# A change to a kernel

A Trainium2 kernel in Tile. Each change is traced through the code before it is run; then its result is given, and at the end why.

## The inputs

From the reference program:

~~~python
D_MODEL = 1024
BATCH = 1
SEQ = 512
DEPTH = 2
N_MIXERS = 2
N_GLA = (DEPTH + 1) // 2
N_MLA = DEPTH // 2
EPS = 1e-6
GLA_HEADS = 4
GLA_DK = D_MODEL // 2 // GLA_HEADS
GLA_DV = D_MODEL // GLA_HEADS
GLA_GATE_RANK = 16
GLA_TAU = 16.0
GLA_CHUNK = 64
MLA_HEADS = 8
MLA_NOPE = 128
MLA_ROPE = 64
MLA_VDIM = 128
MLA_Q_RANK = 384
MLA_KV_RANK = 256
ROPE_THETA = 10000.0
Q_BLOCK = 128
D_FF = -(-8 * D_MODEL // (3 * 256)) * 256
DEPTH_2 = 1
POOL_WIDTH = D_MODEL // 2
POOL_GROUPS = 4
POOL_GROUP_WIDTH = POOL_WIDTH // POOL_GROUPS
POOL_WINDOWS = (2, 4, 8, 16)
CONV_WIDTH = D_MODEL // 2
CONV_KERNEL = 31
N_BRANCHES = 2
IN_WIDTH = POOL_WIDTH + 2 * CONV_WIDTH + N_BRANCHES * D_MODEL
PEER_HEADS = 8
PEER_KEY_DIM = 256
PEER_HALF_DIM = PEER_KEY_DIM // 2
N_KEYS = 128
N_EXPERTS = N_KEYS * N_KEYS
PEER_TOPK_HALF = 16
PEER_TOPK = 16
PEER_CHUNK = 128
N_MOD = 6
_drawn_inputs = setup_inputs
def setup_inputs(seed=0):
    out = dict(first_inputs(seed))
    for name, value in second_inputs(seed + 1).items():
        if name != "x":
            out[name + "_2"] = value
    return out
def setup_inputs(seed=0):
    import zlib
    import numpy as np
    out = dict(_drawn_inputs(seed))
    spreads = {}
    factors = {'norm_mix': 2.87,
     'norm_ffn': 2.754,
     'gla_g_out': 4.477,
     'mla_g_q': 8.0,
     'mla_g_kv': 8.0,
     'final_norm': 2.723,
     'ada_b_2': 5.742,
     'norm1_g_2': 4.989,
     'b_in_2': 34.98,
     'pool_scale_2': 6.468,
     'dw_bias_2': 64.0,
     'conv_ln_g_2': 46.677,
     'conv_ln_b_2': 64.0,
     'norm2_g_2': 19.119}
    for name, (base, spread) in spreads.items():
        noise = np.random.default_rng([zlib.crc32(name.encode()), seed]).standard_normal(out[name].shape)
        drawn = base * np.exp(spread * noise) if base else spread * noise
        out[name] = __import__('jax').numpy.asarray(drawn.astype(out[name].dtype))
    for name, factor in factors.items():
        out[name] = (out[name] * factor).astype(out[name].dtype)
    return out
~~~

## The kernel

This version passes the check below. Parts that the changes do not touch are left out, as marked.

~~~python
from contextlib import ExitStack
from itertools import chain
import numpy as np
import concourse.bass as bass
import concourse.tile as tile
from concourse import mybir
from concourse._compat import with_exitstack
F32 = mybir.dt.float32
F32R = mybir.dt.float32r
I32 = mybir.dt.int32
U32 = mybir.dt.uint32
U8 = mybir.dt.uint8
# ... lines 13 to 16 left out
P = 128
S = 512
D = 1024
KD = 8
NT = 4
# ... lines 22 to 25 left out
HU = UB * P // 2
HS = S // 2
GLA_H = 4
MLA_H = 8
# ... lines 30 to 32 left out
PH = 8
GJ = 8
RAW = 2
AHEAD = 1500
JG = 8
NC1 = 48
NC2 = 52
TS = 16
GTOK = 128
TD = S - GTOK
# ... lines 43 to 51 stand in the diff
ST = (3, 2, 2)
N0 = 3
SPILL = [NA // 2 + (2 * i + 1) * (P // 2 - NA // 2) // (2 * NSP) for i in range(NSP)]
ACT_OB = 2
POOL_LO = ("w_query_2",)
MAGIC = 12582912.0
def _r(a):
    return np.arange(a, a + P)
def _blocks():
    seq = []
    def mat(name, layer, rows, cols):
        for k in range(rows):
            seq.append((name, layer, k, cols))
# ... lines 65 to 69 left out
    for h in range(GLA_H):
        cols += [_r(h * P), _r(512 + h * P)]
    for k in range(KD):
        for c in cols[:M0]:
            seq.append(("gla_w_in", 0, k, c))
    for c in cols[M0:]:
        mat("gla_w_in", 0, KD, c)
    for half in range(2):
        for k in range(KD):
            for c in range(4):
                seq.append(("gla_w_in", 0, k, _r(1024 + half * 512 + c * P)))
        for n in range(4):
            mat("gla_w_in", 0, KD, _r(2048 + (half * 4 + n) * P))
    for n in range(8):
        if n == KD - 2:
            align(2 * KD)
        mat("gla_w_out", 0, KD, _r(n * P))
    def ffn(layer):
        for half in range(2):
            for i in range(half * 11, half * 11 + 11):
                mat("ffn_w_in", layer, KD, _r(i * P))
                mat("ffn_w_in", layer, KD, _r(DFF + i * P))
            for n in range(8):
                if half and n == KD - 2:
                    align(22)
                for k in range(half * 11, half * 11 + 11):
                    seq.append(("ffn_w_out", layer, k, _r(n * P)))
    ffn(0)
    for n in (3, 4, 0, 1, 2):
        mat("mla_w_in", 0, KD, _r(n * P))
# ... lines 100 to 107 stand in the diff
            for c in range(4):
                seq.append(("mla_w_kv_up", 0, k, _r((half * 4 + c) * 256 + P)))
    for j in range(4):
        a = 2 * j * 192 + P + 2 * np.arange(32)
        b = a + 192
# ... lines 113 to 118 stand in the diff
            align(2 * KD)
        mat("mla_w_out", 0, KD, _r(n * P))
    ffn(1)
    for n in range(4, 12):
        mat("w_in_2", 0, KD, _r(n * P))
    for n in range(4):
        mat("w_in_2", 0, KD, _r(n * P))
    for n in range(12, 28):
        mat("w_in_2", 0, KD, _r(n * P))
    for g in range(4):
        seq.append(("pool_w_2", g, 0, _r(0)))
    for n in range(8):
        mat("pool_up_2", 0, 4, _r(n * P))
    for n in range(8):
        mat("conv_out_2", 0, 4, _r(n * P))
    for n in range(8):
        if n == KD - 2:
            align(2 * KD)
        mat("w_out_2", 0, KD, _r(n * P))
    for n in range(16):
        mat("w_query_2", 0, KD, _r(n * P))
# ... lines 140 to 156 left out
C_ID, C_IO, C_CM, C_PR, C_FR, C_SG = 0, 128, 256, 384, 448, 449
NC_ = 450
@with_exitstack
def block_kernel(ctx, tc, x_in, ada0, wst, vec, cst, gmask, smask, pos, ada1, ada2, wgate, keys, ust, uex, vex, out):
    nc = tc.nc
    V, A_, T_, G_, SP = nc.vector, nc.scalar, nc.tensor, nc.gpsimd, nc.sync
    const = ctx.enter_context(tc.tile_pool(name="const", bufs=1))
    keep = ctx.enter_context(tc.tile_pool(name="keep", bufs=1))
    wp = ctx.enter_context(tc.tile_pool(name="wp", bufs=2))
    sm = ctx.enter_context(tc.tile_pool(name="sm", bufs=2))
    ps = ctx.enter_context(tc.tile_pool(name="ps", bufs=1, space=PSUM))
    main = ExitStack()
    mn = main.enter_context(tc.tile_pool(name="mn", bufs=1))
    dr = ctx.enter_context(tc.tile_pool(name="dr", bufs=1, space=DRAM))
    def bank(tag="mm"):
        return ps.tile([P, S], F32, tag=tag, bufs=4, name=tag)
    vt = const.tile([P, VOFF["dw_kernel_2"]], F32, name="vt")
    ct = const.tile([P, NC_], F32, name="ct")
    with tc.high_priority(3 * AHEAD):
        SP.dma_start(vt, vec[:, :VOFF["dw_kernel_2"]])
        SP.dma_start(ct, cst)
    ident = ct[:, C_ID:C_ID + P]
# ... lines 179 to 185 left out
    for i, w in enumerate((256, 384, 512, D)):
# ... lines 187 to 191 left out
    hh = [keep.tile([P, S], F32R, name=f"hh{k}") for k in range(KD)]
    hl = [keep.tile([P, S], F32R, name=f"hl{k}") for k in range(KD)]
    mods = [keep.tile([P, 48], F32, name=f"mod{l}") for l in range(3)]
    sca = keep.tile([P, 48], F32, name="sca")
    state = {"i": 0, "pre": [], "ahead": 0}
    def split(hi, lo, src, eng=None):
        state["split"] = (A_.copy(hi, src), (eng or V).tensor_sub(lo, src, hi.bitcast(F32)))
    def parts(raw, eng=None):
        w = []
        for i in range(2):
            hi = wp.tile([P, HU], F32R, tag="whi", bufs=4, name="whi")
            lo = wp.tile([P, HU], F32R, tag="wlo", bufs=4, name="wlo")
            split(hi, lo, raw[:, i * HU:(i + 1) * HU], eng)
            w.append((hi, lo))
# ... lines 206 to 210 left out
    def blk(name, n=1, eng=None):
        while SEQ[state["i"]][0] == "pad":
            state["i"] += 1
        i = state["i"]
        assert SEQ[i][0] == name, (SEQ[i], name)
        u, o = divmod(i, UB)
        assert o + n <= UB
        if state.get("u") != u:
            with tc.high_priority(state["ahead"]):
                raw = wp.tile([P, UB * P], F32, tag="raw", bufs=RAW, name="raw")
                SP.dma_start(raw, wst[u])
                state["w"] = parts(raw, G_ if name in POOL_LO else eng)
            state["u"] = u
        state["i"] = i + n
        return part(state["w"], o * P, n * P)
# ... lines 226 to 232 stand in the diff
        ws = [[blk(name, eng=G_) for _ in ah] for _ in range(count)]
        pre = [bank() for _ in range(count)]
        for half in range(2):
            cs = halves(half)
            for p, w in zip(pre, ws):
                for k, (wh, wl) in enumerate(w):
                    mm3(p[:, cs], wh, wl, ah[k][:, cs], al[k][:, cs], k == 0, k == len(ah) - 1)
        state["pre"] = pre
    def proj(name, ah, al, tag="mm"):
        if state["pre"]:
            return state["pre"].pop(0)
        p = bank(tag)
        n = len(ah)
        for k in range(n):
            wh, wl = blk(name)
            mm3(p, wh, wl, ah[k], al[k], k == 0, k == n - 1)
        return p
    def silu_c(name, l):
        s = sm.tile([P, KD], F32, name=f"sc{l}", bufs=1)
        A_.activation(s, vc(name, 0, KD), AF.Silu)
        return s
    def ada(l, w, sc, bias, pieces=range(6)):
        for p in pieces:
            acc = mn.tile([P, D], F32, tag="acc", bufs=1, name="acc")
            for k in range(KD):
                raw = mn.tile([P, D], F32, tag="araw", bufs=2, name="araw")
                SP.dma_start(raw, w[k * P:(k + 1) * P, p * D:(p + 1) * D])
                if k == 0:
                    V.tensor_scalar(acc, raw, sc[:, 0:1], None, op0=ALU.mult)
                else:
                    V.scalar_tensor_tensor(acc, raw, sc[:, k:k + 1], acc, op0=ALU.mult, op1=ALU.add)
                yield
            hi = mn.tile([P, D], F32R, tag="araw", bufs=2, name="ahi")
            lo = mn.tile([P, D], F32R, tag="araw", bufs=2, name="alo")
            split(hi, lo, acc, eng=G_)
            yield
            pm = bank("acc")
            for n in range(8):
                for i, a in enumerate((hi, lo)):
                    T_.matmul(pm[:, 2 * n:2 * n + 2], a[:, n * P:(n + 1) * P], ones_r, start=i == 0, stop=i == 1)
            V.tensor_add(mods[l][:, p * 8:(p + 1) * 8], pm[:, 0:16:2], bias[:, p * 8:(p + 1) * 8])
# ... lines 274 to 283 left out
        V.scalar_tensor_tensor(o, sc_, 1.0, g, op0=ALU.add, op1=ALU.mult)
        return o
    def small(name, tag, n, dt=F32):
        return sm.tile([P, NT], dt, tag=f"{name}{tag}", name=name)[:, :n]
# ... lines 288 to 290 left out
        V.tensor_single_scalar(i, v.bitcast(I32), 1, op=ALU.logical_shift_right)
# ... lines 292 to 298 left out
    def colsums(p, col, s, width):
        for c in range(s.shape[-1] // P):
            T_.matmul(p[:, col + c:col + c + 1], s[:, c * P:(c + 1) * P], inv[width], start=True, stop=True)
    def bcast(y):
        n = y.shape[-1]
        p = bank("acc")
        for c in range(n):
            T_.transpose(p[:, c * P:(c + 1) * P], y[:, c:c + 1].to_broadcast([P, P]), ident)
        return p[:, :n * P]
    class Sq:
# ... lines 309 to 311 left out
        def add(self, src, scale=None, half=None):
# ... lines 313 to 315 left out
            kw = {} if scale is None else {"scale": scale}
            state["sq"] = A_.activation(s, src[:, cs], AF.Square, **kw)
# ... lines 318 to 334 left out
        def mean(self, tag, half=None, eps=EPS):
# ... lines 336 to 338 left out
            if self.apart:
                V.reduce_sum(v, p[:, :(self.apart + 1) * NT].rearrange("p (i c) -> p c i", c=NT),
                             axis=mybir.AxisListType.X)
# ... lines 342 to 350 left out
                tt = mn.tile([P, S], F32, tag="tmp", bufs=2, name="tmp")
# ... lines 352 to 373 left out
    def output_norm(name, ah, al, gate, gain, shift, first, count=3):
# ... lines 375 to 384 left out
    with tc.tile_pool(name="st", bufs=1) as st, tc.high_priority(2 * AHEAD):
# ... lines 386 to 390 left out
        last = {}
# ... lines 392 to 420 left out
        def scaled(k):
            xr.append(st.tile([P, S], F32, tag="xr", bufs=3, name="xr"))
            then(V, "tensor_mul", xr[k], x[k], rs0)
        def normed(k):
            m = md[k]
            kw = dict(bias=m[:, 0:1], scale=m[:, 2:3])
# ... lines 427 to 479 left out
    with tc.tile_pool(name="gla", bufs=1) as gp:
        gm = gp.tile([P, 8, P], U8, name="gm")
        gi = mn.tile([P, 8, P], I32, tag="acc", bufs=1, name="gi")
        SP.dma_start(gi, gmask)
        G_.tensor_copy(gm, gi)
        smk = gp.tile([P, S], F32, tag="at", bufs=4, name="smk")
        SP.dma_start(smk, smask)
        wg = gp.tile([16, S], F32, tag="kn", bufs=3, name="wg")
# ... lines 488 to 498 left out
        glr = gp.tile([16, S], F32, tag="kn", bufs=3, name="glr")
# ... lines 500 to 508 left out
                m = gp.tile([P, S], F32, tag="vn", bufs=8, name="mz")
# ... lines 510 to 521 left out
        def intra(b, q, k):
            b4 = b.rearrange("p (c i) -> p c i", c=NT)
            last = b4[:, :, P - 1:P]
            qx = gp.tile([P, S], F32, tag="qi", bufs=3, name="qi")
# ... lines 526 to 533 left out
            a = gp.tile([P, S], F32, tag="at", bufs=4, name="at")
            G_.memset(a, 0.0)
            a4 = a.rearrange("p (c i) -> p c i", c=NT)
            for li, s in enumerate(LEVELS + (0,)):
                if li == KXL:
# ... lines 539 to 541 left out
                    kn = gp.tile([P, S], F32, tag="kn", bufs=3, name="kn")
# ... lines 543 to 570 left out
        def output(h, vn, sr, a, qx, kn, el):
            st = None
            po = [bank("acc"), bank("acc")]
# ... lines 574 to 602 left out
        def values():
            pv = [bank("mm") for _ in range(NT)]
            for k in range(KD):
                wh, wl = blk("gla_w_in", 4)
                for c in range(NT):
                    s = slice(c * P, (c + 1) * P)
                    T_.matmul(pv[c], hh[k][:, s], wh, start=k == 0, stop=False)
                    T_.matmul(pv[c], hl[k][:, s], wh, start=False, stop=False)
                    T_.matmul(pv[c], hh[k][:, s], wl, start=False, stop=k == KD - 1)
            out_ = []
            for c in range(NT):
                v_ = gp.tile([P, S], F32, tag="vn", bufs=8, name="vn")
                A_.copy(v_, pv[c])
                out_.append(v_)
            return out_
        qk, ins, vn, sr, og = {}, {}, {}, {}, []
        bs, n = gates()
        for what in GLA_ORDER.split():
            kind, h = what[0], int(what[1])
            if kind == "q":
                qk[h] = [first.pop(0) if first else qk_tile(i) for i in range(2)]
                step(3)
            elif kind == "i":
                ins[h] = intra(bs[h], *qk[h])
            elif kind == "v":
                vn[h] = values()
            elif kind == "r":
                p = proj("gla_w_in", hh, hl)
# ... lines 631 to 633 left out
            else:
                if h == 2:
                    for i, o in enumerate(og):
                        split(hh[i], hl[i], o)
                    og = []
                og += output(h, vn[h // 2], [sr[2 * h], sr[2 * h + 1]], *ins[h])
        rest()
        for i, o in enumerate(og):
            split(hh[4 + i], hl[4 + i], o)
        output_norm("gla_w_out", hh, hl, mods[0][:, 16:24], gains(0, 1, vc("norm_ffn", 0, KD)),
                    mods[0][:, 24:32], "ffn_w_in")
    def ffn(l, sqs, norm, first):
        gate = mods[l][:, 40:48]
        with tc.tile_pool(name=f"ffn{l}", bufs=1) as fp:
            for half in range(2):
                fh, fl = [], []
                for i in range(11):
                    p = proj("ffn_w_in", hh, hl)
                    s = fp.tile([P, S], F32, tag="s", bufs=2, name="s")
                    A_.activation(s, p, AF.Silu)
                    p = proj("ffn_w_in", hh, hl)
# ... lines 655 to 657 left out
                    split(a, c, s)
                    fh.append(a)
                    fl.append(c)
                    step(3)
                for n in range(KD - 2 * half):
                    residual(n, proj("ffn_w_out", fh, fl), gate)
                    if half:
                        for sq, scale in sqs:
                            sq.pool = sq.pool or fp
                            sq.add(x[n], scale=scale and scale(n))
            rest()
            tail("ffn_w_out", fh, fl, gate, sqs, norm)
            ahead(first, hh, hl)
    side["g"] = chain(ada(0, ada1[0], sc0, vc("ada_b", 0, 48), [5]), ada(1, ada1[1], sc0, vc("ada_b", 48, 48)))
    sq0 = Sq(mn, "a", KD, D)
# ... lines 673 to 676 left out
    def rope(mp):
        posi = mp.tile([P, S], I32, tag="m5", name="posi")
        SP.dma_start(posi, pos.to_broadcast([P, S]))
        ang = mp.tile([P, S], F32, tag="m6", name="ang")
        V.tensor_copy(ang, posi)
        V.tensor_scalar(ang, ang, ct[:, C_FR:C_FR + 1], None, op0=ALU.mult)
        cosT = mp.tile([P, S], F32, name="cosT")
        sinT = mp.tile([P, S], F32, name="sinT")
        tp = 2.0 * np.pi
        parts = []
        r_ = tp
        for _ in range(5):
            m, ex = np.frexp(r_)
            c_ = float(np.ldexp(np.round(m * 2048) / 2048, int(ex))) if r_ else 0.0
            parts.append(c_)
            r_ -= c_
        tq = mp.tile([P, S], F32, tag="m7", name="tq")
        V.tensor_scalar(tq, ang, 1.0 / (tp * 2048), MAGIC, op0=ALU.mult, op1=ALU.add)
        V.tensor_scalar(tq, tq, MAGIC, 2048.0, op0=ALU.subtract, op1=ALU.mult)
        V.scalar_tensor_tensor(ang, tq, -parts[0], ang, op0=ALU.mult, op1=ALU.add)
        tw = mp.tile([P, S], F32, tag="pr", bufs=4, name="tw")
        V.scalar_tensor_tensor(sinT, tq, -parts[1], ang, op0=ALU.mult, op1=ALU.add)
        V.tensor_scalar(tw, sinT, 1.0 / tp, MAGIC, op0=ALU.mult, op1=ALU.add)
        V.tensor_scalar(tw, tw, MAGIC, None, op0=ALU.subtract)
        V.scalar_tensor_tensor(ang, tw, -parts[0], ang, op0=ALU.mult, op1=ALU.add)
        for i in range(1, 5):
            V.scalar_tensor_tensor(ang, tq, -parts[i], ang, op0=ALU.mult, op1=ALU.add)
            V.scalar_tensor_tensor(ang, tw, -parts[i], ang, op0=ALU.mult, op1=ALU.add)
        PI = 3.1415925
        V.tensor_scalar(ang, ang, PI, -PI, op0=ALU.min, op1=ALU.max)
        A_.activation(sinT, ang, AF.Sin)
        V.tensor_scalar(sinT, sinT, ct[:, C_SG:C_SG + 1], None, op0=ALU.mult)
        V.tensor_scalar(tw, ang, float(np.pi / 2), None, op0=ALU.add)
        V.tensor_scalar(tq, tw, float(np.pi), -tp, op0=ALU.is_gt, op1=ALU.mult)
        V.tensor_add(tw, tw, tq)
        V.tensor_scalar(tw, tw, PI, -PI, op0=ALU.min, op1=ALU.max)
        A_.activation(cosT, tw, AF.Sin)
        return cosT, sinT
    with tc.tile_pool(name="mla", bufs=1) as mp:
        cq = {}
        ch, cl = {}, {}
        def latent(ns, width):
            sq = Sq(mn, "a", len(ns), width)
            for n in ns:
                p = proj("mla_w_in", hh, hl)
                c = mp.tile([P, S], F32, tag=f"m{n}", name="cq")
                A_.copy(c, p)
                sq.add(c)
                cq[n] = c
            return sq
        def latent_norm(ns, sq, gname, tag):
            rs = bcast(sq.rsqrt(tag))
            for i, n in enumerate(ns):
                V.scalar_tensor_tensor(cq[n], cq[n], vc(gname, i), rs, op0=ALU.mult, op1=ALU.mult)
                kw = {"tag": "pT", "bufs": 4} if n > 2 else {}
                ch[n] = mp.tile([P, S], F32R, name=f"ch{n}", **kw)
                cl[n] = mp.tile([P, S], F32R, name=f"cl{n}", **kw)
                split(ch[n], cl[n], cq[n])
        skv = latent((3, 4), 256)
        last = state["sq"]
        sqq = latent((0, 1, 2), 384)
        with tc.issue_after(state["norm"].ins), tc.issue_after(last.ins):
            cosT, sinT = rope(mp)
# ... lines 740 to 759 stand in the diff
            for k in range(2):
                wh, wl = blk("mla_w_kv_up", 4)
                for c in range(NT):
                    s = slice(c * P, (c + 1) * P)
                    T_.matmul(pv[c], ckh[k][:, s], wh, start=k == 0, stop=False)
                    T_.matmul(pv[c], ckl[k][:, s], wh, start=False, stop=False)
                    T_.matmul(pv[c], ckh[k][:, s], wl, start=False, stop=k == 1)
            for c in range(NT):
                A_.copy(vn[c][:, half * 512:(half + 1) * 512], pv[c])
        scale = 192.0 ** -0.5
        cm = ct[:, C_CM:C_CM + P]
        for j in range(4):
            pa = proj("mla_w_q_up", cqh, cql)
            qr = mp.tile([P, S], F32, tag="qr", bufs=2, name="qr")
            V.tensor_mul(qr, pa, cosT)
            pb = proj("mla_w_q_up", cqh, cql)
# ... lines 776 to 794 stand in the diff
                    V.tensor_scalar(mx[:, 1:2], mx[:, 0:1], -scale, None, op0=ALU.mult)
                    pr = mp.tile([P, S], F32, tag="pr", bufs=4, name="pr")
                    A_.activation(pr[:, :n], sc[:, :n], AF.Exp, bias=mx[:, 1:2], scale=scale,
                                  accum_out=mx[:, 2:3])
                    V.reciprocal(mx[:, 3:4], mx[:, 2:3])
                    V.tensor_scalar(pr[:, :n], pr[:, :n], mx[:, 3:4], None, op0=ALU.mult)
                    pt = bank("acc")
                    for kb in range(qb + 1):
                        T_.transpose(pt[:, kb * P:(kb + 1) * P], pr[:, kb * P:(kb + 1) * P], ident)
                    pT = mp.tile([P, S], F32, tag="pT", bufs=4, name="pT")
                    V.tensor_copy(pT[:, :n], pt[:, :n])
                    for kb in range(qb + 1):
                        T_.matmul(po[:, qs], vn[kb][:, h * P:(h + 1) * P], pT[:, kb * P:(kb + 1) * P],
                                  start=kb == 0, stop=kb == qb)
                A_.copy(hh[h], po)
                V.tensor_sub(hl[h], po, hh[h].bitcast(F32))
        output_norm("mla_w_out", hh, hl, mods[1][:, 16:24], gains(1, 1, vc("norm_ffn", KD, KD)),
                    mods[1][:, 24:32], "ffn_w_in")
    side["g"] = ada(2, ada2, silu_c("c_2", 1), vc("ada_b_2", 0, 48))
    sq1, sg1 = Sq(mn, "a", KD, D), Sq(None, "b", KD, D)
    m1s = []
    def norm_both(half):
        m2 = sg1.mean("o", half, 0.0)
        m1 = sq1.mean("n", half)
        V.scalar_tensor_tensor(m2, m1, EPS, m2, op0=ALU.mult, op1=ALU.add)
        r2 = rsqrt(m2, "o")
        g = sca[:, 4 * KD:5 * KD]
        if half == 0:
            gains(2, 0, vc("norm1_g_2", 0, KD))
            V.tensor_mul(g, g, vc("final_norm", 0, KD))
        modulated(bcast(r2), g, mods[2][:, 0:KD], half)
        m1s.append(m1)
# ... lines 827 to 832 left out
    with tc.tile_pool(name="b2", bufs=1) as bp:
        PADC = TAPS - 1
# ... lines 835 to 837 left out
        for n in range(4):
            p = proj("w_in_2", hh, hl)
            t = bp.tile([P, PADC + S], F32, tag=f"glu{n}", name="glu")
            V.memset(t[:, :PADC], 0.0)
            A_.activation(t[:, PADC:], p, AF.Identity, bias=vc("b_in_2", 4 + n))
            glu.append(t)
        yc = []
        for n in range(4):
            p = proj("w_in_2", hh, hl)
            t = mn.tile([P, S], F32, tag="tmp", bufs=2, name="tmp")
            A_.activation(t, p, AF.Sigmoid, bias=vc("b_in_2", 8 + n))
# ... lines 849 to 861 left out
        def conv3():
            for j in range(TAPS):
                a, w = tap(3, j)
                if j == 0:
                    A_.activation(yc[3], a, AF.Identity, scale=w, bias=vc("dw_bias_2", 3))
                else:
                    t = bp.tile([P, S], F32, tag="ct", bufs=4, name="ct")
                    A_.activation(t, a, AF.Copy, scale=w)
                    G_.tensor_add(yc[3], yc[3], t)
# ... lines 871 to 873 left out
        for g in range(4):
            p = proj("w_in_2", hh, hl)
            step(4)
            w = WINDOWS[g]
            pt = bp.tile([P, 16 + S], F32, tag="pp", bufs=2, name="pp")
            G_.memset(pt[:, :16], 0.0)
            A_.activation(pt[:, 16:], p, AF.Identity, bias=vc("b_in_2", g))
            cur, sh = pt, 1
            while sh < w:
                nx = bp.tile([P, 16 + S], F32, tag="pq", bufs=2, name="pq")
                G_.memset(nx[:, :16], 0.0)
                G_.tensor_add(nx[:, 16:], cur[:, 16:], cur[:, 16 - sh:16 + S - sh])
                cur, sh = nx, sh * 2
            mean = bp.tile([P, S], F32, tag="pm", bufs=1, name="pm")
            V.scalar_tensor_tensor(mean, cur[:, 16:], 1.0 / w, pt[:, 16:], op0=ALU.mult, op1=ALU.subtract)
            e = sm.tile([P, 16], F32, tag="e16", name="e16")
            V.tensor_mul(e, cur[:, 16:32], ct[:, C_PR + 16 * g:C_PR + 16 * g + 16])
            V.tensor_sub(mean[:, :16], e, pt[:, 16:32])
            a = bp.tile([P, S], F32R, name=f"ph{g}")
            c = bp.tile([P, S], F32R, name=f"pl{g}")
            split(a, c, mean)
            ph_.append(a)
            pl_.append(c)
        sg, g3 = [], conv3()
        for n in range(16):
            p = proj("w_in_2", hh, hl)
            t = bp.tile([P, S], F32, name=f"sg{n}")
            last = A_.activation(t, p, AF.Sigmoid, bias=vc("b_in_2", 12 + n))
# ... lines 902 to 908 left out
        for g in range(4):
            p = bank("mm")
            wh, wl = blk("pool_w_2")
            mm3(p, wh, wl, ph_[g], pl_[g], True, True)
            t = mn.tile([P, S], F32, tag="tmp", bufs=2, name="tmp")
# ... lines 914 to 927 left out
        for n in range(4):
            V.scalar_tensor_tensor(yc[n], yc[n], vc("conv_ln_g_2", n), rs, op0=ALU.mult, op1=ALU.mult)
            t = mn.tile([P, S], F32, tag="tmp", bufs=2, name="tmp")
            A_.activation(t, yc[n], AF.Sigmoid, bias=vc("conv_ln_b_2", n))
            V.scalar_tensor_tensor(yc[n], yc[n], vc("conv_ln_b_2", n), t, op0=ALU.add, op1=ALU.mult)
            ch_.append(bp.tile([P, PADC + S], F32R, tag=f"glu{n}", name="ch")[:, :S])
            cl_.append(bp.tile([P, 16 + S], F32R, tag=("pp", "pq")[n // 2], bufs=2, name="cl")[:, :S])
# ... lines 935 to 946 left out
    with tc.tile_pool(name="peer", bufs=1) as pp:
# ... lines 948 to 957 left out
                raw = wp.tile([P, 2048], F32, tag="raw", bufs=RAW, name="raw")
                SP.dma_start(raw.rearrange("p (j d) -> p j d", j=4) if rearr else raw, src)
                return parts(raw, eng)
        def up(j2, eng=None, spill=None):
# ... lines 962 to 973 left out
        def back(j2, spill):
            for jj in range(2):
                a = pp.tile([P, TD], F32, tag="a", bufs=NA, name="a")
                SP.dma_start(a, spilled[spill + jj])
                acts[2 * j2 + jj] = a
        with tc.tile_pool(name="sel", bufs=1) as sp:
            cho = {}
            def select(c, h, q1, q2):
                if c not in cho:
                    cho[c] = (sp.tile([P, PH, 2, 16], F32, tag="vv", bufs=3, name="vv"),
                              sp.tile([P, PH, 2, 16], U32, tag="ii", bufs=3, name="ii"),
                              sp.tile([P, PH, 16], F32, tag="top", bufs=3, name="top"),
                              sp.tile([P, PH, 16], U32, tag="po", bufs=3, name="po"))
                vv, ii, top, po = cho[c]
                p = bank("acc")
                for half, q in enumerate((q1, q2)):
                    T_.matmul(p[:, half * P:(half + 1) * P], q, ky[:, half, :], start=True, stop=True)
# ... lines 991 to 1000 left out
                G_.tensor_add(cd[:, :NC1].rearrange("p (a b) -> p a b", b=16),
                             vv[:, h, 0, :3, None].to_broadcast([P, 3, 16]),
                             vv[:, h, 1, None, :].to_broadcast([P, 3, 16]))
                G_.tensor_add(cd[:, NC1:].rearrange("p (a b) -> p a b", b=4),
                             vv[:, h, 0, 3:, None].to_broadcast([P, 13, 4]),
                             vv[:, h, 1, None, :4].to_broadcast([P, 13, 4]))
                tv, ti = top[:, h, :], po[:, h, :]
# ... lines 1008 to 1013 left out
            def choose(c):
                vv, ii, top, po = cho.pop(c)
                g = sp.tile([P, PH, 16], F32, tag="g", bufs=1, name="g")
                V.tensor_sub(g, top, top[:, :, 0:1].to_broadcast([P, PH, 16]))
                A_.activation(g, g, AF.Exp)
                sx = sm.tile([P, PH], F32, tag="sx", name="sx")
                V.reduce_sum(sx, g, axis=mybir.AxisListType.X)
                V.reciprocal(sx, sx)
                V.tensor_mul(g, g, sx[:, :, None].to_broadcast([P, PH, 16]))
                If = sp.tile([P, PH, 2, 16], F32, tag="if", bufs=1, name="if_")
                G_.tensor_copy(If, ii)
                fl = []
                for op, by in ((ALU.logical_shift_right, 4), (ALU.logical_shift_right, 2),
                               (ALU.bitwise_and, 12), (ALU.bitwise_and, 3)):
                    du = sp.tile([P, PH, 16], U32, tag="du", bufs=2, name="du")
                    V.tensor_single_scalar(du, po, by, op=op)
                    df = sp.tile([P, PH, 16], F32, tag=f"df{len(fl)}", bufs=1, name="df")
                    A_.copy(df, du)
                    fl.append(df)
# ... lines 1033 to 1040 left out
                res = [g]
                for half, df in enumerate((s4, b12)):
                    e = sp.tile([P, PH, 16], F32, tag=f"ix{half}", bufs=1, name="e")
                    for h0 in range(0, PH, 2):
                        hs = slice(h0, h0 + 2)
                        eq = sp.tile([P, 2, 16, 16], F32, tag="eq", bufs=2, name="eq")
                        V.tensor_tensor(out=eq, in0=df[:, hs, :, None].to_broadcast([P, 2, 16, 16]),
                                        in1=iota[:, None, None, 0:16].to_broadcast([P, 2, 16, 16]),
                                        op=ALU.is_equal)
                        G_.tensor_mul(eq, eq, If[:, hs, half, None, :].to_broadcast([P, 2, 16, 16]))
                        V.reduce_sum(e[:, hs], eq, axis=mybir.AxisListType.X)
                    res.append(e)
                return [r.rearrange("p h k -> p (h k)") for r in res]
            todo = list(enumerate(SPILL))
            def fill(n):
                for _ in range(min(n, len(todo))):
                    i, j2 = todo.pop(0)
# ... lines 1058 to 1068 stand in the diff
                A_.mul(nit, p[:, 2 * P:3 * P], -1.0)
                io4 = iota[:, None, :].to_broadcast([P, 4, P])
                rows = IT[1][:, c0:c0 + P]
                dg = sp.tile([P, 2, P], F32, tag="dg", bufs=1, name="dg")
                V.tensor_scalar(dg[:, 0], rows, -7.5, 1.0 / 16, op0=ALU.add, op1=ALU.mult)
                V.tensor_scalar(dg[:, 0], dg[:, 0], MAGIC, None, op0=ALU.add)
                V.tensor_scalar(dg[:, 0], dg[:, 0], MAGIC, None, op0=ALU.subtract)
                V.scalar_tensor_tensor(dg[:, 1], dg[:, 0], -16.0, rows, op0=ALU.mult, op1=ALU.add)
                for s in range(c0 // TS, (c0 + P) // TS):
                    if s % 4 == 0:
                        hs = slice(s * TS - c0, s * TS - c0 + 64)
# ... lines 1080 to 1087 left out
                    for t4 in range(TS // 4):
# ... lines 1089 to 1091 left out
                        ts = slice(t0 % 64, t0 % 64 + 4)
                        (G_ if t4 else V).tensor_mul(
# ... lines 1094 to 1099 left out
                        else:
                            for t in range(4):
                                A_.activation(ob[:, t], iota, AF.Abs, bias=nit[:, t0 - c0 + t:t0 - c0 + t + 1])
                            A_.activation(ob, ob, AF.Relu, bias=1.0, scale=-1.0)
                        p = bank("acc")
                        for t in range(4):
                            T_.matmul(p[:, t * P:(t + 1) * P], ob[:, t, :], oa[:, t, :], start=True, stop=True)
                        A_.copy(st[:, :, t4 * 4:t4 * 4 + 4].rearrange("p j t -> p t j"),
# ... lines 1108 to 1111 left out
            for h in range(PH):
                qq, ql = [], []
                for half in range(2):
                    p = proj("w_query_2", hh, hl)
                    t = sp.tile([P, 3 * P], F32, tag="q", bufs=4, name="q")
                    A_.copy(t, p[:, P:])
                    l = sp.tile([P, P], F32, name=f"ql{h}_{half}")
                    A_.copy(l, p[:, 0:P])
                    qq.append(t)
                    ql.append(l)
                for c in range(1, NT):
                    cs = slice((c - 1) * P, c * P)
                    select(c, h, qq[0][:, cs], qq[1][:, cs])
                late.append(ql)
            for c in range(1, NT):
                matrices(c)
            for h in range(PH):
                select(0, h, late[h][0], late[h][1])
            if GTOK:
                res = choose(0)
                V.tensor_copy(gates, res[0])
                V.scalar_tensor_tensor(eidx, res[1], 128.0, res[2], op0=ALU.mult, op1=ALU.add)
            else:
                matrices(0)
# ... lines 1136 to 1145 stand in the diff
                        t = ep.tile([P, P], F32, tag="hs", bufs=2, name="hs")
                        V.tensor_add(t, hh[k][:, :P].bitcast(F32), hl[k][:, :P].bitcast(F32))
                        T_.transpose(p[:, (k % 4) * P:(k % 4 + 1) * P], t, ident)
                        if k % 4 == 3:
                            A_.copy(hn[:, (k - 3) * P:(k + 1) * P], p)
                y = ep.tile([P, D], F32, name="y")
                act = ep.tile([P, P], F32, name="act")
                for i in range(2 * P):
                    n = i % P
                    r = ep.tile([P, D], F32, tag="rows", bufs=NROW, name="rows")
                    G_.indirect_dma_start(out=r, out_offset=None, in_=uex if i < P else vex,
                                          in_offset=bass.IndirectOffsetOnAxis(ap=eidx[:, n:n + 1], axis=0))
                    if i < P:
                        V.scalar_tensor_tensor(r, r, 1.0, hn, op0=ALU.mult, op1=ALU.mult,
                                               accum_out=act[:, n:n + 1])
# ... lines 1161 to 1168 left out
                for k in range(KD):
                    if k % 4 == 0:
                        p = bank("mm")
                    T_.transpose(p[:, (k % 4) * P:(k % 4 + 1) * P], y[:, k * P:(k + 1) * P], ident)
# ... lines 1173 to 1191 left out
            for g in range(P // GJ):
                Wh, Wl = [], []
                for j in range(g * GJ, (g + 1) * GJ):
# ... lines 1195 to 1200 left out
                    wl = ep.tile([P, TD], F32R, tag="wl_", bufs=GJ, name="wl_")
                    split(wh, wl, acts[j])
                    Wh.append(wh)
                    Wl.append(wl)
                for half in range(2):
                    acc = [bank("acc") for _ in range(4)]
                    for j4 in range(GJ // 4):
# ... lines 1208 to 1210 left out
                        for j in range(4):
                            for dd in range(4):
                                o = j * 512 + dd * P
                                i = j4 * 4 + j
                                mm3(acc[dd][:, :TD], *part(v, o, P), Wh[i], Wl[i],
                                    i == 0, i == GJ - 1)
                    for dd in range(4):
                        n = half * 4 + dd
                        last = V.scalar_tensor_tensor(x[n][:, GTOK:], acc[dd][:, :TD], mods[2][:, 40 + n:41 + n],
                                                      x[n][:, GTOK:], op0=ALU.mult, op1=ALU.add)
                    ups(GJ // 4)
                    with tc.issue_after(last.ins):
# ... lines 1223 to 1254 left out
def _constants():
# ... lines 1256 to 1265 left out
    for n, s in enumerate(LEVELS):
        lo, up = (i // s) % 2 == 0, (i // s) % 2 == 1
        gm[:, n] = lo[:, None] & up[None, :] & ((i // (2 * s))[:, None] == (i // (2 * s))[None, :])
    gm[:, 7] = np.eye(P)
    sm = np.ones((P, S), np.float32)
    sm[:, ::P] = 0.0
    return c, gm, sm
def kernel(**inputs):
# ... lines 1274 to 1298 left out
    args = [nc.dram_tensor(k, v.shape, mybir.dt.from_np(v.dtype), kind="ExternalInput").ap()
            for k, v in arrays.items()]
    args.append(nc.dram_tensor("out_0_dram", (D, S), F32, kind="ExternalOutput").ap())
# ... lines 1302 to 1306 left out
~~~

## The check

Each version is built for the chip and then run in the instruction-level simulator with its race detector on. The run must end, and the outputs must be finite and agree with the reference within bounds. A version can fail by a data race, a semaphore race, a deadlock, NaN or inf, wrong values, a read of memory that it has not written, or a refusal by the build. The simulator fills memory that was never written with NaN and refuses most reads of bytes that still belong to an earlier tile. Tile gives a tile its slot at its first write; tiles of one tag take their slots in the order in which the code first writes them, while other ready work may be reordered; a deadlock over slots is found when the kernel is built. The race detector takes semaphore waits and drains, with what follows from them, as order. Queue order serves between TensorE's matmuls and transposes, except in the row-tile case below; on another engine it does not order a compute instruction's write after an earlier compute instruction's read, whatever the distance. It also counts as data races, when nothing orders them, two engines on one PSUM bank and 32-partition quadrant, reads included; two matmuls from different row tiles of one tiling mode into one bank and quadrant; and two Pool instructions in which different Q7 cores both read or both write the same 16 partitions, the cores being counted from each operand's start partition. A wait on an engine's compute instruction covers its earlier compute instructions. Most reads of SBUF or PSUM bytes last written under another tensor's name are refused, padding included.

## Change 1, to the kernel above

~~~diff
--- before.py
+++ after.py
@@ -43,9 +43,10 @@
 NA = 16
 NROW = 7
 NSP = 12
-FILL = 2
+FILL = (3, 2, 2)
 FIRST = 16
 M0 = 6
+HNU = 4
 GLA_ORDER = "q0 q1 i0 q2 i1 q3 i2 v0 r0 r1 i3 r2 r3 o0 o1 v1 r4 r5 r6 r7 o2 o3"
 RECT = 32
 KXL = 1
@@ -100,8 +101,6 @@
     e = 640 + 2 * np.arange(32)
     mat("mla_w_in", 0, KD, np.concatenate([e, e + 1, e, e + 1]))
     mat("mla_w_in", 0, KD, np.concatenate([e + 1, e, e + 1, e]))
-    for h in range(MLA_H):
-        mat("mla_w_kv_up", 0, 2, _r(h * 256))
     seq.extend([("pad",)] * ((-len(seq)) % 4))
     for half in range(2):
         for k in range(2):
@@ -113,6 +112,7 @@
         mat("mla_w_q_up", 0, 3, np.concatenate([a, a + 1, b, b + 1]))
         mat("mla_w_q_up", 0, 3, np.concatenate([a + 1, a, b + 1, b]))
         for h in (2 * j, 2 * j + 1):
+            mat("mla_w_kv_up", 0, 2, _r(h * 256))
             mat("mla_w_q_up", 0, 3, _r(h * 192))
     for n in range(8):
         if n == KD - 2:
@@ -226,7 +226,7 @@
     def mm3(out_, wh, wl, ah, al, first, last):
         T_.matmul(out_, wh, ah, start=first, stop=False)
         T_.matmul(out_, wh, al, start=False, stop=False)
-        T_.matmul(out_, wl, ah, start=False, stop=last)
+        state["mm"] = T_.matmul(out_, wl, ah, start=False, stop=last)
     def halves(half):
         return slice(0, S) if half is None else slice(half * HS, (half + 1) * HS)
     def ahead(name, ah, al, count=3):
@@ -740,20 +740,16 @@
         latent_norm((3, 4), skv, "mla_g_kv", "o")
         ckh, ckl = [ch[3], ch[4]], [cl[3], cl[4]]
         pa = proj("mla_w_in", hh, hl)
-        kr = mp.tile([P, S], F32, name="kr")
+        kr = mp.tile([P, S], F32, tag="qr", bufs=2, name="kr")
         V.tensor_mul(kr, pa, cosT)
         pb = proj("mla_w_in", hh, hl)
         t = mn.tile([P, S], F32, tag="tmp", bufs=2, name="tmp")
         V.tensor_mul(t, pb, sinT)
         V.tensor_add(kr, kr, t)
+        krh, krl = [mp.tile([P, S], F32R, name=f"kr{i}") for i in range(2)]
+        split(krh, krl, kr)
         latent_norm((0, 1, 2), sqq, "mla_g_q", "n")
         cqh, cql = [ch[n] for n in range(3)], [cl[n] for n in range(3)]
-        kn = []
-        for h in range(MLA_H):
-            p = proj("mla_w_kv_up", ckh, ckl)
-            t = mp.tile([P, S], F32, tag=f"m{h}", name="kn")
-            A_.copy(t, p)
-            kn.append(t)
         vn = [mp.tile([P, 1024], F32, name=f"mv{c}") for c in range(NT)]
         for half in range(2):
             pv = [bank("acc") for _ in range(NT)]
@@ -776,19 +772,31 @@
             t = mn.tile([P, S], F32, tag="tmp", bufs=2, name="tmp")
             V.tensor_mul(t, pb, sinT)
             V.tensor_add(qr, qr, t)
+            qs_ = []
+            for hj in range(2):
+                t = mp.tile([P, S], F32R, tag=f"m{4 + (2 * j + hj) % 4}", name="qs")
+                hi, lo = slice(hj * 64, hj * 64 + 64), slice(64 - hj * 64, 128 - hj * 64)
+                A_.copy(t[hi], qr[hi])
+                G_.tensor_sub(t[lo], qr[hi], t[hi].bitcast(F32))
+                qs_.append(t)
             for hj in range(2):
                 h = 2 * j + hj
-                p = proj("mla_w_q_up", cqh, cql)
-                qn = mp.tile([P, S], F32, tag="qn", bufs=2, name="qn")
-                A_.copy(qn, p)
+                kn = [mp.tile([P, S], F32R, tag=f"m{2 * i + h % 2}", name="kn") for i in range(2)]
+                split(*kn, proj("mla_w_kv_up", ckh, ckl))
+                qn = [mp.tile([P, S], F32R, tag=f"qn{i}", bufs=2, name="qn") for i in range(2)]
+                split(*qn, proj("mla_w_q_up", cqh, cql))
                 rr = slice(hj * 64, hj * 64 + 64)
+                qx = qs_[hj]
                 po = bank("acc")
                 for qb in range(NT):
                     n = (qb + 1) * P
                     qs = slice(qb * P, (qb + 1) * P)
                     sc = bank("mm")
-                    T_.matmul(sc[:, :n], qn[:, qs], kn[h][:, :n], start=True, stop=False)
-                    T_.matmul(sc[:, :n], qr[rr, qs], kr[rr, :n], start=False, stop=True)
+                    T_.matmul(sc[:, :n], qn[0][:, qs], kn[0][:, :n], start=True, stop=False)
+                    T_.matmul(sc[:, :n], qx[:, qs], krh[:, :n], start=False, stop=False)
+                    T_.matmul(sc[:, :n], qx[rr, qs], krl[rr, :n], start=False, stop=False)
+                    T_.matmul(sc[:, :n], qn[1][:, qs], kn[0][:, :n], start=False, stop=False)
+                    T_.matmul(sc[:, :n], qn[0][:, qs], kn[1][:, :n], start=False, stop=True)
                     V.tensor_add(sc[:, qs], sc[:, qs], cm)
                     mx = sm.tile([P, 4], F32, tag="mx", bufs=4, name="mx")
                     V.reduce_max(mx[:, 0:1], sc[:, :n], axis=mybir.AxisListType.X)
@@ -1058,11 +1066,12 @@
                     up(j2, spill=2 * i)
             def matrices(c):
                 res = choose(c)
-                fill(FILL)
+                fill(FILL[c - 1])
                 c0 = c * P - GTOK
                 p = bank("acc")
-                for i in range(3):
-                    T_.transpose(p[:, i * P:(i + 1) * P], res[i], ident)
+                with tc.issue_after(state["mm"].ins):
+                    for i in range(3):
+                        T_.transpose(p[:, i * P:(i + 1) * P], res[i], ident)
                 for i in range(3):
                     A_.copy(IT[i][:, c0:c0 + P], p[:, i * P:(i + 1) * P])
                 nit = sp.tile([P, P], F32, tag="nit", bufs=1, name="nit")
@@ -1136,10 +1145,12 @@
             fill(NSP)
             for j2 in range(NA // 2):
                 up(j2, eng=V)
+                if j2 == HNU:
+                    mark = state["mm"]
         with tc.tile_pool(name="exp", bufs=1) as ep:
             def gathered():
                 hn = ep.tile([P, D], F32, name="hn")
-                with tc.high_priority(2 * AHEAD):
+                with tc.high_priority(2 * AHEAD), tc.issue_after(mark.ins):
                     for k in range(KD):
                         if k % 4 == 0:
                             p = bank("acc")
~~~

### Trace

1. Hunks in diff order.
 - Constants: `FILL` becomes (3, 2, 2); `HNU = 4` is new.
 - Weight order: the eight `mla_w_kv_up` key-part blocks leave the front and go, two per head, before that head's `mla_w_q_up`.
 - `mm3`: keeps its last matmul in `state["mm"]`.
 - MLA setup: `kr` takes tag `qr`; F32R tiles `kr0`, `kr1` are added; the loop making all eight `kn` goes.
 - MLA loop: `qs` tiles in m4 to m7 by ScalarE and Pool; per-head `kn` pairs in m0 to m3; `qn0`/`qn1` pairs; five score matmuls instead of two.
 - `matrices`: `fill(FILL[c - 1])`, and transposes issued after `state["mm"]`.
 - Expert part: `mark` is taken at j2 == 4, and `gathered` is issued after it.

2. Weight order. The code per j calls `proj("mla_w_q_up")` twice, then per head `proj("mla_w_kv_up", ckh, ckl)` and `proj("mla_w_q_up", cqh, cql)`. The list per j gives two rope `mat` calls of 3 blocks, then per head 2 kv blocks and 3 q blocks. For j=0, h=0 the names meet `assert SEQ[i][0] == name`, and the same holds at j=3, h=7. Sixteen blocks were removed before the pad to a multiple of 4, so the pad is unchanged modulo 4, and the total before `mla_w_out` is the same. The `blk(..., 4)` reads stay aligned.

3. Is the score sum right? `kr` holds its 64 rotary rows twice, because its columns are `[e, e + 1, e, e + 1]`. With hj=0, `t[0:64]` is the high part and `t[64:128]` the low part of `qr[0:64]`. With hj=1 the halves swap. So `qx` times `krh` over 128 rows gives (high + low) times k-high, and `qx[rr]` times `krl[rr]` adds high times k-low. The three nope products complete the sum. All operands are F32R. The first matmul has `start=True`, the last `stop=True`, and the group stays in one bank of at most 512 columns. The arithmetic is sound.

4. Pool write: `G_.tensor_sub(t[lo], qr[hi], t[hi].bitcast(F32))`. Both inputs start at one partition (0 or 64) and the output at the other. Could different Q7 cores clash on the same partitions? The hj=0 instruction reads 0 to 63 and writes 64 to 127 with cores 0 to 3; hj=1 reads 64 to 127 and writes 0 to 63 with the same cores. Each m tag always carries one parity: m4 and m6 are hj=0, m5 and m7 hj=1. A later full-width Pool weight split reuses `wlo` slots read by matmuls behind the score matmuls, which themselves waited for this Pool write. That chain orders them.

5. Slots m0 to m7. `cq` held m0 to m4, and `posi`, `ang`, `tq` held m5 to m7. Their last uses are in `latent_norm` and `rope`, earlier in the code and independent of attention, so these slots come free. `kn` of head h+2 reuses the slots of head h after its score matmuls. `kr` in tag `qr` is released after `split(krh, krl, kr)`, and two buffers are enough for `qr` of j=0 and j=1.

6. Removed block: which lifetimes ended with it? The loop over all eight `proj("mla_w_kv_up", ckh, ckl)` ran before attention, so apart from the value matmuls it was the last reader of `ckh`, `ckl`. Now the last reader is head 7's projection. These tiles are made in `latent_norm`, which the diff leaves alone: `kw = {"tag": "pT", "bufs": 4} if n > 2 else {}`. For ns = (3, 4) four tiles are written in tag `pT`: ch3, cl3, ch4, cl4. They fill all four slots.

7. Question: does anything else need a `pT` slot before head 7's projection? Yes. In head 0, qb=0, `pT = mp.tile([P, S], F32, tag="pT", bufs=4, name="pT")` is first written by `V.tensor_copy(pT[:, :n], pt[:, :n])`. That is the fifth tile of the tag and needs one of ch3, cl3, ch4, cl4 released. Every one of them is read by each later `proj("mla_w_kv_up", ckh, ckl)`: `mm3` reads `ah[k]` and `al[k]` for k = 0 and 1. So head 0's copy waits for head 7's projection.

8. Could the scheduler run the projections for heads 1 to 7 early and so release the tiles? Ready work may be reordered, but tiles of one tag are first written in code order. In tag `acc`, head 0 writes `pt` of qb=0, then `po` by a matmul that reads `pT`, then `pt` of qb=1. `po` cannot be written without `pT`, so `pt` of qb=1 cannot either.
 In tag `pr` (4 buffers), the transpose of qb=0 releases one. The probabilities of head 0, qb=1 to 3, and head 1, qb=0, then fill all four, and none can be transposed.
 In tag `mm` (4 banks), `sc` of head 1, qb=1, 2 and 3 are never drained by the Exp into `pr`, which leaves one bank. Through it j=1's projections and head 2's projections can pass one after another. Then `sc` of head 2, qb=0, takes the last bank and needs a `pr` too.
 The projection for head 3 comes after that `sc` in the tag, so it gets no bank. Heads 3 to 7 never project. The release of ch3 to cl4 never comes, and the cycle is closed.

9. Before the change the same sharing was safe: all kv projections and the value matmuls preceded the first `pT` in the code and needed nothing from attention. No unseen line lies between `latent_norm` and its use that rebinds `ckh` or `ckl`: `ckh, ckl = [ch[3], ch[4]], [cl[3], cl[4]]` holds the tagged tiles themselves.

10. Remaining places. c runs 1, 2, 3 in `matrices`, so `FILL[c - 1]` is in range; j2 runs 0 to 7, so `mark` is set at 4. `state["mm"]` has been set by the `w_query_2` projections before `matrices(1)`. The edges from `issue_after` point to earlier instructions on TensorE, so they form no cycle by themselves. The row-half matmul with `krl[rr]` uses row tile 0 or 64 once per `sc` bank, and another head writes that bank only after its readers release it. New space is about 6 KiB per partition (`kr0`, `kr1`, `qn0`, `qn1` against old `kr` and `qn`); the total cannot be formed from the printed lines.

11. Weighing. Step 8's cycle holds on every schedule, since it rests on four slots kept to head 7 and one needed in head 0. It would be met while the kernel is built, before any value or race is examined. The other places show no fault. The forecast is a deadlock over the `pT` slots.

Verdict before the run: it deadlocks (chance of passing: 3 in 100).

### Result

The version deadlocked.

~~~text
DeadlockException: Deadlock detected!
Tile araw_7703 (needed by I-7704, InstDMACopy from kernel.py::259) is waiting for a slot of tag 'araw' (without tag= or offset=, a tile's tag is its name) of pool 'mn' (bufs=2); all of that tag's slots are held by ahi_7613, alo_7614.
Tile pT_5867 (needed by I-5868, InstTensorCopy from kernel.py::813) is waiting for a slot of tag 'pT' (without tag= or offset=, a tile's tag is its name) of pool 'mla' (bufs=4); all of that tag's slots are held by ch3_5591, ch4_5596, cl3_5592, cl4_5597.
Tile pr_5996 (needed by I-5997, InstActivation from kernel.py::805) is waiting for a slot of tag 'pr' (without tag= or offset=, a tile's tag is its name) of pool 'mla' (bufs=4); all of that tag's slots are held by pr_5880, pr_5901, pr_5924, pr_5977.
Tile whi_6650 (needed by I-6652, InstTensorCopy from kernel.py::198) is waiting for a slot of tag 'whi' (without tag= or offset=, a tile's tag is its name) of pool 'wp' (bufs=4); all of that tag's slots are held by whi_6104, whi_6108, whi_6377, whi_6381.
Tile raw_6975 (needed by I-6976, InstDMACopy from kernel.py::221) is waiting for a slot of tag 'raw' (without tag= or offset=, a tile's tag is its name) of pool 'wp' (bufs=2); all of that tag's slots are held by raw_6648, raw_6906.
Tile mm_6143 (needed by I-6144, InstMatmult from kernel.py::795) is waiting for a slot of tag 'mm' (without tag= or offset=, a tile's tag is its name) of pool 'ps' (bufs=4); all of that tag's slots are held by mm_5986, mm_6007, mm_6030, mm_6124.
If the tiles on a line above must be live at the same time, raise bufs= for their tag or give some of them another tag.
  line 1313, in kernel: with _tile.TileContext(nc) as tc:
~~~

## Trying a fix

Steps 6 to 8 found it: pT_5867 waits while ch3_5591, cl3_5592, ch4_5596 and cl4_5597 hold all four `pT` slots until head 7's projection. A repair can separate these lifetimes; letting `pT` share `pr`, whose tiles die quickly, pays for four private tiles.

~~~diff
--- before.py
+++ after.py
@@ -729,7 +729,6 @@
             for i, n in enumerate(ns):
                 V.scalar_tensor_tensor(cq[n], cq[n], vc(gname, i), rs, op0=ALU.mult, op1=ALU.mult)
-                kw = {"tag": "pT", "bufs": 4} if n > 2 else {}
-                ch[n] = mp.tile([P, S], F32R, name=f"ch{n}", **kw)
-                cl[n] = mp.tile([P, S], F32R, name=f"cl{n}", **kw)
+                ch[n] = mp.tile([P, S], F32R, name=f"ch{n}")
+                cl[n] = mp.tile([P, S], F32R, name=f"cl{n}")
                 split(ch[n], cl[n], cq[n])
         skv = latent((3, 4), 256)
@@ -810,5 +809,5 @@
                     for kb in range(qb + 1):
                         T_.transpose(pt[:, kb * P:(kb + 1) * P], pr[:, kb * P:(kb + 1) * P], ident)
-                    pT = mp.tile([P, S], F32, tag="pT", bufs=4, name="pT")
+                    pT = mp.tile([P, S], F32, tag="pr", bufs=4, name="pT")
                     V.tensor_copy(pT[:, :n], pt[:, :n])
                     for kb in range(qb + 1):
~~~

Each `pr` tile is last read by its transposes and each `pT` tile by its value matmuls, before the next block in code order, so four shared slots cannot close a cycle. Four 2 KiB tiles replace four `pT` slots, leaving the pool total equal to the failing version's. The risk is what the deadlock hid: change 1's Pool writes across partition halves, or a race. A pass is likelier than not. Chance of passing: 82 in 100.

The patched version passed the check.

The pass confirms that parting the lifetimes cures the fault for the check; the patched version was not run on a chip. It also clears the forecast's risks there: Pool writes and races. All of change 1 stays; the price is slots: probabilities and their transposes share four instead of having four each. `tw` of `rope` also has tag `pr`, but ends at `A_.activation(cosT, tw, AF.Sin)`, before attention.

## Why change 1 failed

The deciding rule is that tiles of one tag share its slots and are first written in code order, so a cycle closes when every slot of the tag is held by a tile whose last read waits for the blocked tile. It comes from the stated Tile rules.

On a chip. The build stops while the instructions are being ordered, so no program exists and nothing reaches a chip.

The trace in hindsight. Steps 6 to 8 decided it, and they hold: the slots stayed with the latent tiles, and the full tags stand where step 8 counted them.

Step 1 speaks of eight key-part blocks; they are sixteen, two for each of eight heads, as step 2 counts.

The first run stopped in the build, so it tested neither step 4's ordering of the Pool writes nor step 10's edges. The patched version keeps the Pool subtraction, the row-half `krl[rr]` matmul and both `issue_after` hunks, and its pool total equals the failing version's. It passes the check, so none of these places failed there; the pass does not prove step 4's particular chain.

To carry over. When a change moves reads from before a loop into it, list the tiles they read and look whether any share a slot tag with tiles the loop writes. For each new tile of that tag that the last moved read must wait for, by data or by slot order, count whether it can get a slot before that read.
